# A change to a kernel

A Trainium2 kernel in raw Bass. Each change is traced through the code before it is run; then its result is given, and at the end why.

## The inputs

From the reference program:

~~~python
D_MODEL = 1024
BATCH = 1
SEQ = 1024
DEPTH = 1
GLA_HEADS = 4
GLA_DK = D_MODEL // 16
GLA_DV = D_MODEL // 8
GLA_RANK = 16
GLA_GATE_NORM = 16.0
ML_HEADS = 4
ML_DK = D_MODEL // 16
ML_DV = D_MODEL // 8
ML_CONV = 4
S5_GROUP = 16
S5_WIDTH = D_MODEL // 2
S5_GROUPS = S5_WIDTH // S5_GROUP
S5_STATE = 64
S5_DT_MIN = 0.001
S5_DT_MAX = 0.1
CHUNK = 64
FFN_HIDDEN = ((8 * D_MODEL + 767) // 768) * 256
N_BRANCH = 3
RMS_EPS = 1e-6
IN_SIZES = (
    GLA_HEADS * GLA_DK,
    GLA_HEADS * GLA_DK,
    GLA_HEADS * GLA_DV,
    GLA_RANK,
    GLA_HEADS * GLA_DV,
    ML_HEADS * ML_DK,
    ML_HEADS * ML_DK,
    ML_HEADS * ML_DV,
    ML_HEADS,
    ML_HEADS,
    ML_HEADS * ML_DV,
    S5_WIDTH,
    N_BRANCH * D_MODEL,
)
IN_DIM = sum(IN_SIZES)
DEPTH_2 = 2
MEM_LEN = 256
HEAD_DIM = 64
N_MIX_HEADS = D_MODEL // HEAD_DIM
N_MEM_HEADS = 4
N_TOK_HEADS = N_MIX_HEADS - N_MEM_HEADS
TOK_WIDTH = N_TOK_HEADS * HEAD_DIM
MEM_WIDTH = N_MEM_HEADS * HEAD_DIM
Q_LORA = 384
def setup_inputs(seed=0):
    out = dict(first_inputs(seed))
    for name, value in second_inputs(seed + 1).items():
        if name != "x":
            out[name + "_2"] = value
    return out
def setup_inputs(seed=0):
    import zlib
    import numpy as np
    out = dict(_drawn_inputs(seed))
    spreads = {}
    factors = {'ml_conv_b': 6.677,
     'ml_i_b': 7.322,
     's5_lam_re': 200.0,
     's5_glu_b': 8.0,
     'branch_gate_b': 8.0,
     'mla_q_norm_2': 8.0,
     'mla_kv_norm_2': 8.0,
     'lru_conv_b_2': 20.096,
     'lru_b_rgate_2': 64.0,
     'lru_b_igate_2': 56.961,
     'ln_g_2': 40.268,
     'ln_b_2': 21.52}
    for name, (base, spread) in spreads.items():
        noise = np.random.default_rng([zlib.crc32(name.encode()), seed]).standard_normal(out[name].shape)
        drawn = base * np.exp(spread * noise) if base else spread * noise
        out[name] = jnp.asarray(drawn.astype(out[name].dtype))
    for name, factor in factors.items():
        out[name] = (out[name] * factor).astype(out[name].dtype)
    return out
~~~

## The kernel

This version passes the check below. Parts that the changes do not touch are left out, as marked.

~~~python
import math
from contextlib import ExitStack
import numpy as np
import concourse.bass as bass
from concourse import mybir
F32 = mybir.dt.float32
F32R = mybir.dt.float32r
I32 = mybir.dt.int32
BF16 = mybir.dt.bfloat16
ACT = mybir.ActivationFunctionType
ALU = mybir.AluOpType
AX = mybir.AxisListType
P = 128
D = 1024
T = 1024
DT = D // P
HALF = 512
CH = T // P
# ... lines 19 to 30 left out
HK = FT // 2
OUT_SLOTS = 51
TOK_HEADS = 12
MEM_HEADS = 4
MEM = 256
QK = 96
# ... lines 37 to 43 left out
    at = 0
# ... lines 45 to 56 left out
    at = 0
# ... lines 58 to 64 left out
    def __init__(self, sem, n=0):
        self.sem, self.n = sem, n
    def at(self, k):
        return self.sem, self.n + k
class Link:
    def __init__(self, eng, count):
        self.eng, self.count, self.k, self.i, self.per = eng, count, 0, None, 0
# ... lines 72 to 80 left out
    def close(self, iters=1):
        if self.i is not None:
            assert self.k == self.per, (self.k, self.per)
        self.count.n += self.k * iters
class Part:
    def __init__(self, sp=None, pe=None, act=None, dve=None, pool=None):
        self.sp, self.pe, self.act, self.dve, self.pool = sp, pe, act, dve, pool
        self.left = ()
# ... lines 89 to 92 left out
        first = min(waiting, key=lambda w: w[:2])
        yield first[0]
        at = next(first[2], None)
# ... lines 96 to 100 left out
def together(programs):
    for _ in ordered(*programs):
        pass
MM = 0.231
def build(nc, a):
    ctx = ExitStack()
    with ctx:
        names = {}
        spans = []
        def sb_in(scope, name, shape, dt=F32, high=False):
# ... lines 111 to 122 left out
        def sb_over(name, shape, dt, at):
            return nc.alloc_sbuf_tensor_at(name, shape, dt, offset=at)
# ... lines 125 to 130 left out
        def split_in(scope, name, n, cols=T, high=False):
# ... lines 132 to 135 left out
        def sem_again(name):
            return spare.pop(0) if spare else sem(name)
        def over(counts):
            for count, times in counts:
                spare.append(Count(count.sem, count.n + times))
        ps = ctx.enter_context(nc.psum_tensor("ps", [P, 8, HALF], F32))
        pair = [ps[:, 2 * p:2 * p + 2, :].rearrange("p a n -> p (a n)") for p in range(4)]
# ... lines 143 to 153 left out
        def C(name, lo=0, hi=None):
            at, n = CONST[name]
            return cst[:, at + lo:at + (n if hi is None else hi)]
        ident, ones = C("ident"), C("ones")
# ... lines 158 to 206 left out
        def linear(nm, kt, rhs, plan, emit, own=None, ntok=T, split_to=None, aside=None,
                   aside_act=None):
            ktp = kt
            U = len(plan)
# ... lines 211 to 311 left out
                def _(act):
                    if aside_act is not None:
                        aside_act(act)
                    together([refilled.act(act, None)])
                    evacuate("act", act)
                @block.vector
                def _(dve):
                    if aside is not None:
                        aside(dve)
                    evacuate("dve", dve)
# ... lines 322 to 347 left out
        def token_major(chunks, cols, kt, lhs, dest, aside=None, aside_act=None):
# ... lines 349 to 354 left out
                def _(sp):
                    feed_raw(sp, None, s0, slots)
# ... lines 357 to 383 left out
                def _(dve):
                    if aside is not None:
                        aside(dve)
                    for c in range(1, chunks, 2):
                        dve.wait_ge(pe_done.sem, base + slots - 1 + c + 1)
                        dest(c, nc.vector.tensor_copy, ps[:, c, 0:cols])
                @block.gpsimd
                def _(pool):
                    for sl in range(slots):
                        rest_of_slot(pool, None, s0 + sl + RING, slots)
            pe_done.n += slots - 1 + chunks
            stream["slot"] += slots
        left = []
# ... lines 397 to 399 left out
            def on_sp(sp):
                for n in slots:
                    yield 4.0
                    if n + RAW < n_slots:
                        sp.wait_ge(w_split.sem, n + 1)
                        sp.dma_start(raw_w[:, n % RAW], a["w"][n + RAW]).then_inc(w_full[n % RAW].sem, 16)
            def on_act(act, link):
                for n in slots:
                    yield 0.2
                    round_slot(act, None, n, 0)
# ... lines 410 to 420 left out
                def _(sp):
                    together([p.sp(sp) for p in parts if p.sp])
                @block.tensor
                def _(pe):
                    together([p.pe(pe) for p in parts if p.pe])
                @block.scalar
                def _(act):
                    link = Link(act, act_own)
                    together([p.act(act, link) for p in parts if p.act])
                    link.close()
                @block.vector
                def _(dve):
                    link = Link(dve, dve_own)
                    together([p.dve(dve, link) for p in parts if p.dve])
                    link.close()
                @block.gpsimd
                def _(pool):
                    link = Link(pool, pool_own)
                    together([p.pool(pool, link) for p in parts if p.pool])
                    link.close()
# ... lines 441 to 452 left out
                    def _(sp):
                        for count in self.sems:
                            sp.wait_ge(count.sem, count.n)
# ... lines 456 to 466 left out
        PAIRS = ((4, 5), (6, 7))
# ... lines 468 to 474 left out
        def dense(at, nm, kt, rhs, plan, emit, banks, pace=1.0, store=None, jobs=None, needs=None, due=None,
                  keep=0):
# ... lines 477 to 575 left out
            def on_sp(sp):
                return ordered(fetch(sp), stores(sp)) if store else fetch(sp)
# ... lines 578 to 585 left out
        def dense_tokens(at, lhs, dest, banks, pace=1.0, store=None):
# ... lines 587 to 645 left out
            def on_sp(sp):
                return ordered(fetch(sp), stores(sp)) if store else fetch(sp)
# ... lines 648 to 653 left out
        def statistic(at, total, ready, banks, width, dg, st, root=True):
# ... lines 655 to 693 left out
            def on_act(act, link):
                yield at + 1.8
                act.wait_ge(half_stat.sem, ss)
                nc.scalar.activation(st[:, 1], st[:, 0], ACT.Sqrt).then_inc(half_root.sem, 1)
# ... lines 698 to 700 left out
        tokens = lambda h: slice(h * HALF, (h + 1) * HALF)
        LATE_HALVES = [(u, (0, 1)) for u in range(4)] + [(u, (h,)) for h in range(2) for u in range(4, 8)]
        EARLY_HALVES = [(u, (h,)) for h in range(2) for u in range(4)]
        def split_block(n, src, parts, mul=None, func=None):
# ... lines 705 to 726 left out
                def _(pool):
                    for t in range(1, n, 2):
                        rest(pool, nc.gpsimd, t)
# ... lines 730 to 737 left out
                def _(sp):
                    sp.dma_start(dst, src).then_inc(loaded.sem, 16)
                    loaded.n += 16
                    sp.wait_ge(loaded.sem, loaded.n)
# ... lines 742 to 744 left out
                def _(sp):
                    for count, dst, src in transfers:
                        sp.dma_start(dst, src).then_inc(count.sem, 16)
                        count.n += 16
# ... lines 749 to 751 left out
                def _(sp):
                    sp.wait_ge(count.sem, count.n)
        mem_k_out = nc.dram_tensor("mem_k_out", (2, 65, MEM_HEADS, MEM), F32, kind="Internal").ap()
        mem_v_out = nc.dram_tensor("mem_v_out", (2, P, MEM // P, MEM_HEADS, P), F32, kind="Internal").ap()
        kv_written = sem("mem_kv_written")
# ... lines 757 to 762 left out
        H = split_in(h_scope, "h", DT)
# ... lines 764 to 783 left out
        from_h = moving(H)
# ... lines 785 to 792 left out
        with ExitStack() as scope:
# ... lines 794 to 889 left out
                def on_sp(sp):
                    for n in range(8 + RAW, RING + 8 + RAW):
                        yield split_at[n - RAW] + 2.6
                        sp.wait_ge(w_split.sem, n - RAW + 1)
                        sp.dma_start(raw_w[:, n % RAW], a["w"][n]).then_inc(w_full[n % RAW].sem, 16)
# ... lines 895 to 1076 left out
            def emit(e, link, m, cols, tile, src):
                if m < 2:
                    return nc.scalar.activation(q[:, m, cols], src, ACT.Copy, scale=DK ** -0.5)
                if m < 4:
                    return nc.vector.tensor_copy(k_[:, m - 2, cols], src)
# ... lines 1082 to 1088 stand in the diff
            over([(silu_s, 1), (wide_s, 1), (picked, ADA_EARLY // 4), (fold_s, 1), (sq_s, 16), (acc_s, 14), (scaled_s, 16),
                  (biased_s, 8), (hi_s, 16), (lo_dve_s, 8), (lo_pool_s, 8), (ada_done, ADA_EARLY),
                  *((x, 16) for x in x_s)])
        x0_scope.close()
# ... lines 1093 to 1154 left out
                def _(dve):
                    nc.vector.memset(raw[:, :, 0:3], 0.0)
# ... lines 1157 to 1160 left out
        outbox = Outbox(box_scope, "outbox", 2)
        def gate_to_memory(at, b, outbox, banks, pace, keep=0):
# ... lines 1163 to 1168 left out
        def merge_part(at, n, b, parts, scope, outbox, banks, pace=1.0, split_to=None, jobs=None, needs=None, keep=1):
# ... lines 1170 to 1418 left out
                                                          sem("gla_state_sums"), sem("gla_states"))
            y_t, y_s, sq_s, sum_t = sem("gla_y"), sem("gla_y_taken"), sem("gla_squares"), sem("gla_sums")
# ... lines 1421 to 1593 left out
                def on_act(act, link):
                    for m in range(4):
                        yield gate.end * (m + 1) / 4 + 3.5
                        act.wait_ge(gated_s.sem, m + 1)
                        nc.scalar.activation(YP[0][:, m], Y[:, m], ACT.Copy).then_inc(hi_s.sem, 1)
# ... lines 1599 to 1622 left out
                def on_act(act, link):
                    for m, (out, *_) in enumerate(conv_places):
                        yield times[m] + 8.0
                        act.wait_ge(conv_s.sem, m + 1)
                        nc.scalar.activation(out, out, ACT.Silu).then_inc(silu_s.sem, 1)
                def on_sp(sp):
                    for m, (out, box, *_) in enumerate(conv_places):
                        yield times[m] + 9.5
                        sp.wait_ge(silu_s.sem, m + 1)
                        sp.dma_start(ml_qk_out[:, m], out).then_inc(box, 16)
# ... lines 1633 to 1655 left out
        spilled = nc.dram_tensor("spilled_sum", (P, DT, T), F32, kind="Internal").ap()
# ... lines 1657 to 1956 left out
        with ExitStack() as scope:
# ... lines 1958 to 2000 left out
            U = lambda n: 44.0 + 10.5 * n
# ... lines 2002 to 2012 left out
                def on_dve(dve, link):
                    for t in (0, 2):
                        yield 3.6 + 3.0 * t
                        rest(dve, nc.vector, t, lo_dve)
# ... lines 2017 to 2324 left out
        MP = split_in(mp_scope, "merged_parts", DT)
# ... lines 2326 to 2328 left out
                def on_act(act, link):
                    for t in range(4):
                        yield -8.0 + 1.1 * t
                        nc.scalar.activation(YP[0][:, t], Y[:, t], ACT.Copy).then_inc(y_hi_s.sem, 1)
# ... lines 2333 to 2345 left out
        H = MP
        from_h = moving(H)
# ... lines 2348 to 2352 left out
        with ExitStack() as scope:
# ... lines 2354 to 2385 left out
            H_AT = [ends[0] + 30.5, ends[1] + 33.5]
            def residual(h, ready):
                A = ends[h] + 9.0
                cols = tokens(h)
                def on_sp(sp):
                    for t in range(8):
                        yield A + 1.7 * t + 3.0
                        sp.wait_ge(*res_s.at(8 * h + t + 1))
                        sp.dma_start(spilled[:, t, cols], x1[:, t, cols]).then_inc(stored.sem, 16)
# ... lines 2395 to 2433 left out
            def normed(h, ready):
                A = H_AT[h]
# ... lines 2436 to 2503 left out
        with ExitStack() as scope:
# ... lines 2505 to 2619 left out
            def products():
# ... lines 2621 to 2709 left out
                def on_dve(dve, link):
# ... lines 2711 to 2725 left out
                    def results():
                        for g in range(WINO):
# ... lines 2728 to 2739 left out
                            tt(gate[:, tokens(1)], bank(3), copies[:, 2], ALU.add).then_inc(pre_s.sem, 1)
                            yield G(g, 6) + 0.3
# ... lines 2742 to 2755 stand in the diff
                def on_sp(sp):
# ... lines 2757 to 2785 left out
        H = tuple(sb_over(f"h2_{part}", [P, DT, T], F32R, hid_at + n * DT * T * 4) for n, part in enumerate(("hi", "lo")))
        from_h = moving(H)
        c = sb_over("latents", [P, 5, T], F32, hid_at + 2 * DT * T * 4)
        with ExitStack() as scope:
# ... lines 2790 to 2829 left out
            def half_of(j):
                p, k = steps[j]
                return (k, 12 + 2 * k, 34 + k, 45 + k, 56 + 2 * k, 78 + k, 89 + k)[p]
# ... lines 2833 to 3090 left out
                def on_dve(dve, link):
                    return ordered(scaled(dve), rest_of_dve(dve))
# ... lines 3093 to 3125 left out
                def on_act(act, link):
                    for t in range(8):
                        yield A + pace * t + 2.2
                        act.wait_ge(*res_s.at(8 * h + t + 1))
                        nc.scalar.activation(H[0][:, t, cols], X2[:, t, cols], ACT.Copy).then_inc(hi_s.sem, 1)
                return Part(on_sp, None, on_act, on_dve, on_pool)
            parts = [passes()]
            H_AT = [e + 15.0 for e in ends]
# ... lines 3134 to 3169 left out
        def attention(iters, U, dq, keys_n, scale, q_of, k_of, v_of, out_of, sfx, rounded, project=None, gating=None,
# ... lines 3171 to 3221 left out
            with ExitStack() as scope:
# ... lines 3223 to 3226 left out
                if causal:
                    neg = [q_of(0)[QK:QK + CH, b * P:(b + 1) * P].bitcast(F32R) for b in range(2)]
                    row_out = nc.dram_tensor("att_rows", (2, CH * P), F32, kind="Internal").ap()
                    row_s, row_in = sem_again("att_rows_written"), sem_again("att_rows_loaded")
                    low_s = sem_again("att_low_parts")
                def looped(eng, body):
                    if iters == 1:
                        body(None)
                    else:
# ... lines 3236 to 3242 stand in the diff
                        def _(sp):
                            together([refilled.sp(sp)])
                        @block.gpsimd
                        def _(pool):
                            together([refilled.pool(pool, None)])
                    if causal:
                        @block.sync
                        def _(sp):
# ... lines 3251 to 3254 left out
                            def to_row(u):
# ... lines 3256 to 3258 left out
                                sp.dma_start(row_out[u % 2].rearrange("(c j) -> c j", j=P), neg[u % 2].bitcast(F32)
                                             ).then_inc(row_s.sem, 16)
                                sp.wait_ge(*row_s.at(16 * (u + 1)))
                                if u:
# ... lines 3263 to 3268 stand in the diff
                                if kind == "R":
# ... lines 3270 to 3275 stand in the diff
                                project.key_low(u).then_inc(low_s.sem, 1)
# ... lines 3277 to 3297 left out
                    def _(pe):
                        def body(i):
# ... lines 3300 to 3354 left out
                            for kind, u in seq:
# ... lines 3356 to 3372 left out
                                if kind == "S":
# ... lines 3374 to 3409 left out
                                    if causal and u + 1 < U:
                                        to_rows(u + 1)
                                    weigh(mine[-1])
                        looped(pe, body)
# ... lines 3414 to 3419 stand in the diff
                            if part == "V" and u == 0:
# ... lines 3421 to 3540 left out
            pe_s.n += len(steps) * iters
            pe_o.n += len(steps) * iters
            act_p.n += len(steps) * iters
            dve_o.n += 2 * U * iters
# ... lines 3545 to 3588 stand in the diff
            sq_total = sb_in(scope, "ln_square_total", [P, T])
            dg = sb_in(scope, "ln_diag", [P, 2, 2, HALF // P, P])
# ... lines 3591 to 3593 left out
            acc_s, shift_s, pre_s, sq_s, acc2_s, sum_s, scaled_s, biased_s, hi_s, lo_dve_s, lo_pool_s = (
# ... lines 3595 to 3597 left out
            narrow_s, moment_s, mdiag_s, var_s, root_s, rdiag_s, mean_s, inverse_s, copied_s, cen_dve_s, cen_pool_s = (
                sem_again("ln_narrow"), sem_again("ln_moments"), sem_again("ln_mean_diagonal"), sem_again("ln_variance"),
                sem_again("ln_root"), sem_again("ln_inverse_diagonal"), sem_again("ln_mean_spread"),
# ... lines 3601 to 3608 stand in the diff
            out = dense(0.0, 8, 8, moving(z_parts), ["dve"] * 8, emit, PAIRS, jobs=LATE_HALVES, needs=needs)
            ends = [out.job_end[(7, (h,))] for h in range(2)]
            E3 = out.job_end[(3, (0, 1))]
            def shift():
                def on_dve(dve, link):
# ... lines 3614 to 3620 left out
                    for n, m in enumerate((4, 5, 6, 7, 0, 1, 2, 3)):
                        yield E3 + 5.0 + 1.3 * n
                        if n == 0:
                            dve.wait_ge(*shift_s.at(1))
                        nc.vector.scalar_tensor_tensor(x[:, m], pair[0], -1.0 / (4 * P * (ALPHA if m >= 4 else 1.0)), x[:, m],
                                                       ALU.mult, ALU.add).then_inc(pre_s.sem, 1)
                def on_pe(pe):
                    yield E3 + 4.0
                    pe.wait_ge(*acc_s.at(3))
                    for h in range(2):
                        mm = nc.tensor.matmul(ps[:, h], ones, total[:, tokens(h)], start=True, stop=True)
# ... lines 3632 to 3730 left out
                def on_sp(sp):
                    for t in range(8):
                        yield A + 1.3 * t + 3.0
                        sp.wait_ge(*biased_s.at(8 * h + t + 1))
                        sp.dma_start(kept[:, t, cols], x[:, t, cols]).then_inc(stored.sem, 16)
# ... lines 3736 to 3776 left out
            used = [(acc_s, 3), (shift_s, 1), (pre_s, 8), (sq_s, 16), (acc2_s, 14), (sum_s, 6), (scaled_s, 16), (biased_s, 16),
                    (narrow_s, 2), (moment_s, 2), (mdiag_s, 2), (var_s, 2), (root_s, 2), (rdiag_s, 2), (mean_s, 2),
# ... lines 3779 to 3789 stand in the diff
                    nc.vector.tensor_tensor(lo[:, m], z[:, m], hi[:, m].bitcast(F32), ALU.subtract).then_inc(lo_s.sem, 1)
            def on_act(act, link):
                for n, m in enumerate(tiles):
                    yield -2.5 + 2.0 * n
                    act.wait_ge(*gated_s.at(first + n + 1))
                    nc.scalar.activation(hi[:, m], z[:, m], ACT.Copy).then_inc(hi_s.sem, 1)
            return Part(None, None, on_act, on_dve)
# ... lines 3797 to 3803 left out
        closing_out = nc.dram_tensor("closing_gate", (P, DT, T), F32, kind="Internal").ap()
        mem_z_out = nc.dram_tensor("mem_heads", (P, 2, T), F32, kind="Internal").ap()
        mem_rows_out = nc.dram_tensor("mem_maxima", (MEM_HEADS * CH, P), F32, kind="Internal").ap()
        mem_z_s = sem_again("mem_heads_written")
        with ExitStack() as scope:
# ... lines 3809 to 3842 left out
            with ExitStack() as s2:
# ... lines 3844 to 3872 left out
                first = dense(0.0, 4, 8, from_h, ["act", "dve", "act", "act"], emit, PAIRS)
# ... lines 3874 to 3880 stand in the diff
                        for t in tiles:
                            yield at + 1.6 * (t - tiles[0])
                            if t == 4:
                                act.wait_ge(act_free.sem, first.freed[0])
# ... lines 3885 to 3928 left out
                    sem_again("mem_k_loaded"), sem_again("mem_v_loaded"), sem_again("mem_rounded"), sem_again("mem_scored"),
# ... lines 3930 to 3934 left out
                def memory_heads(A, S, pace, ready):
# ... lines 3936 to 4009 left out
                    def on_dve(dve, link):
# ... lines 4011 to 4020 left out
                        for u in range(MEM_HEADS):
                            mine = slice(64 * (u % 2), 64 * (u % 2) + 64)
                            other = slice(64 - 64 * (u % 2), 128 - 64 * (u % 2))
                            for t in range(2):
                                yield X(4 * u + 2 * t + 3) + 1.0
                                dve.wait_ge(*sum_s.at(4 * u + 2 * t + 2))
                                link(nc.vector.reciprocal(rec[mine], ps[other, 4 + t]))
                                nc.vector.tensor_tensor(qm[0:64, u, tokens(t)], ps[mine, 4 + t], rec[mine], ALU.mult
                                                        ).then_inc(made_s.sem, 1)
                                dve.wait_ge(*made_s.at(2 * u + t + 1))
# ... lines 4031 to 4037 stand in the diff
                      (taken_s, 8), (neg_s, 1), (row_s, 16), (row_in, 16), (score_s, 16), (exp_s, 16), (sum_s, 16),
                      (made_s, 8)])
                s3.close()
                rope_scope.close()
                h_scope.close()
                Z = sb_in(z_scope, "z", [P, DT, T], high=True)
# ... lines 4044 to 4144 left out
        pairs_scope = ctx.enter_context(ExitStack())
        g_mem = sb_in(lru_scope, "lru_closing_mem", [P, 2, T], high=True)
        qm_pairs = sb_in(pairs_scope, "lru_qm_pairs", [P, 2, T], high=True)
        from_h = moving(H)
        with ExitStack() as scope:
            X3 = sb_in(scope, "x3", [P, DT, T])
# ... lines 4151 to 4157 stand in the diff
                return nc.scalar.activation(g_mem[:, m - 2, cols], src, ACT.Silu)
            early = dense(ready_at[0] + 6.0, 4, 8, from_h, ["act"] * 4, emit, PAIRS, jobs=EARLY_HALVES, needs=there,
                          due=[at + 6.0 for at in ready_at], keep=1)
            def kept(sp):
# ... lines 4162 to 4167 left out
        with ExitStack() as scope:
            Z = sb_in(z_scope, "z", [P, DT, T])
            z_at = spans[-1][0]
            z_hi = sb_in(z_scope, "z_hi", [P, DT, T], F32R)
            zhi_at = spans[-1][0]
            z_lo = sb_over("z_lo", [P, DT, T], F32R, z_at)
            r, ig = (sb_over(name, [P, 2, T], F32, zhi_at + n * 2 * T * 4) for n, name in enumerate(("lru_r", "lru_i")))
            gw = sb_over("lru_gate_w", [P, 2 * SLOT, P], F32, zhi_at + 4 * T * 4)
# ... lines 4176 to 4186 stand in the diff
            def emit(e, link, m, cols, tile, src):
# ... lines 4188 to 4190 left out
            inputs = dense(0.0, 6, 8, from_h, ["act"] * 6, emit, PAIRS)
            JOB = inputs.end / 6
            conv_at = [JOB * (t + 1) + 8.5 for t in range(6)]
            C0 = inputs.end
            R_END = conv_at[5] + 2.0 + 17.0
            def emit(e, link, m, cols, tile, src):
# ... lines 4197 to 4203 stand in the diff
                def on_sp(sp):
                    yield -1.0
                    for j in range(2):
                        sp.dma_start(gw[:, SLOT * j:SLOT * (j + 1)].rearrange("p t m -> p (t m)"), a["lru_gates"][j]
                                     ).then_inc(gw_s.sem, 16)
# ... lines 4209 to 4221 left out
                def on_act(act, link):
# ... lines 4223 to 4226 left out
                    for t in range(6):
# ... lines 4228 to 4231 left out
                        nc.scalar.activation(r[:, t % 2], pair[0], ACT.Sigmoid, bias=V("b_r", t)).then_inc(r_s.sem, 1)
                        yield G[t] + 4.2
                        act.wait_ge(*gates_t.at(2 * t + 2))
                        nc.scalar.activation(ig[:, t % 2], pair[1], ACT.Sigmoid, bias=V("b_i", t)).then_inc(i_s.sem, 1)
                        yield G[t] + 5.5
# ... lines 4237 to 4243 stand in the diff
                def on_pool(pool, link):
                    for t in range(6):
                        yield G[t] + 6.0
                        pool.wait_ge(*i_s.at(t + 1))
                        nc.gpsimd.tensor_tensor(ig[:, t % 2], ig[:, t % 2], xc[:, t % 2], ALU.mult).then_inc(in_s.sem, 1)
                def on_dve(dve, link):
# ... lines 4250 to 4275 left out
                    def decay():
                        for t in range(6):
                            yield G[t] + 4.0
                            dve.wait_ge(*r_s.at(t + 1))
                            nc.vector.tensor_scalar(r[:, t % 2], r[:, t % 2], sp_[:, 1, t:t + 1], None, ALU.mult
                                                    ).then_inc(log_s.sem, 1)
# ... lines 4282 to 4288 stand in the diff
                                                           ).then_inc(one_s.sem, 1)
# ... lines 4290 to 4298 left out
            def gating():
# ... lines 4300 to 4312 left out
                def on_act(act, link):
                    for m in range(6):
                        yield max(at[m] + 3.5, R_END + 0.3 * m)
                        if m == 0:
                            act.wait_ge(*z_s.at(6))
                            act.wait_ge(*gates_t.at(12))
# ... lines 4319 to 4342 stand in the diff
    out = np.zeros((ktp or kt, P, P), np.float32)
# ... lines 4344 to 4357 left out
    tiles = [t for h in halves for t in h]
# ... lines 4359 to 4374 left out
    at, parts = 0, []
# ... lines 4376 to 4381 left out
    for layer in range(2):
# ... lines 4383 to 4421 left out
        at, n = VEC[name]
# ... lines 4423 to 4443 left out
        at, n = CONST[name]
# ... lines 4445 to 4471 left out
        tiles = np.stack(tiles).reshape(-1, SLOT, P, P)
# ... lines 4473 to 4500 left out
~~~

## The check

Each version is built for the chip and then run in the instruction-level simulator with its race detector on. The run must end, and the outputs must be finite and agree with the reference within bounds. A version can fail by a data race, a semaphore race, a deadlock, NaN or inf, wrong values, a read of memory that it has not written, or a refusal by the build. The simulator fills memory that was never written with NaN and refuses most reads of bytes that still belong to an earlier tile.

## Change 1, to the kernel above

~~~diff
--- before.py
+++ after.py
@@ -1082,7 +1082,7 @@
                 return nc.scalar.activation(small[:, cols], src[0:68], ACT.Copy)
             heads_in = dense(H0, 5, 8, from_h, ["act", "act", "dve", "dve", "act"], emit, PAIRS,
                              jobs=[(u, (h,)) for h in range(2) for u in range(4)] + [(4, (0, 1))], needs=there,
-                             due={0: H0, 1: max(H0, FOLDED + 16.0)})
+                             due={0: H0, 1: max(H0, FOLDED + 16.0)}, keep=1)
             side_by_side(modulation(), first_slots(), squares(), *parts, heads_in)
             kv_written.n += 64
             over([(mem_s, 16), (mem_hi, 8), (mem_lo, 8), (one_s, 2), (kv_t, 8), (k_taken, 4), (v_taken, 4)])
@@ -2742,14 +2742,14 @@
                             dve.wait_ge(*prod_t.at(7 * g + 6))
                             dve.wait_ge(*box_free(tile))
                             tt(out[:, tokens(1)], bank(0), copies[:, 1], ALU.add).then_inc(up_s.sem, 1)
+                            nc.vector.tensor_copy(out[:, tokens(0)], bank(0)).then_inc(up_s.sem, 1)
                             dve.wait_ge(*silu_s.at(2 * g + 2))
                             dve.wait_ge(*up_s.at(4 * g + 1))
                             tt(out[:, tokens(1)], out[:, tokens(1)], gate[:, tokens(1)], ALU.mult).then_inc(made_s.sem, 1)
                             yield G(g + 1) + 0.3
                             dve.wait_ge(*prod_t.at(7 * g + 7))
-                            nc.vector.tensor_copy(out[:, tokens(0)], bank(2)).then_inc(up_s.sem, 1)
                             dve.wait_ge(*up_s.at(4 * g + 2))
-                            tt(out[:, tokens(0)], bank(0), out[:, tokens(0)], ALU.subtract).then_inc(up_s.sem, 2)
+                            tt(out[:, tokens(0)], out[:, tokens(0)], bank(2), ALU.subtract).then_inc(up_s.sem, 2)
                             dve.wait_ge(*up_s.at(4 * g + 4))
                             tt(out[:, tokens(0)], out[:, tokens(0)], gate[:, tokens(0)], ALU.mult).then_inc(made_s.sem, 1)
                     return ordered(sums(), results())
@@ -3236,7 +3236,6 @@
                         with eng.Fori(0, iters, 1) as i:
                             body(i)
                 refilled = refill()
-                assert not (causal and left)
                 with nc.Block() as block:
                     if not causal:
                         @block.sync
@@ -3263,6 +3262,7 @@
                                     sp.wait_ge(*row_in.at(16 * u))
                                 sp.dma_start(project.row(u), row_out[u % 2:u % 2 + 1]).then_inc(row_in.sem, 16)
                             opening.loads(sp)
+                            together([refilled.sp(sp)])
                             for kind, u in seq:
                                 if kind == "P" and u < 2 or kind == "R" and u >= 2:
                                     feed(u)
@@ -3270,6 +3270,7 @@
                                     to_row(u)
                         @block.gpsimd
                         def _(pool):
+                            together([refilled.pool(pool, None)])
                             opening.emptied(pool)
                             def key_low(u):
                                 pool.wait_ge(act_free.sem, b_e["act"] + after["act"][at[("K", u, 0)]])
@@ -3414,6 +3415,7 @@
                     @block.scalar
                     def _(act):
                         if causal:
+                            together([refilled.act(act, None)])
                             opening.emptied(act)
                         def take_part(i, part, u):
                             j = at[(part, u, 0)]
@@ -3545,44 +3547,6 @@
             if causal:
                 stream["slot"] += U * iters
                 over([(row_s, 16 * U), (row_in, 16 * U), (low_s, 2 * U)])
-        def memory_branch(layer, qm, Z, pairs=None, behind=(), pairs_scope=None):
-            with ExitStack() as scope:
-                km = sb_in(scope, "mem_k", [65, MEM_HEADS, MEM])
-                vm = sb_in(scope, "mem_v", [P, MEM // P, MEM_HEADS, P])
-                qr = sb_in(scope, "mem_q_rounded", [64, MEM_HEADS, T], F32R)
-                kr = sb_in(scope, "mem_k_rounded", [64, MEM_HEADS, MEM], F32R)
-                k_in, v_in = sem_again("mem_k_loaded"), sem_again("mem_v_loaded")
-                with nc.Block() as block:
-                    @block.sync
-                    def _(sp):
-                        sp.wait_ge(kv_written.sem, kv_written.n)
-                        sp.dma_start(km[:], mem_k_out[layer]).then_inc(k_in.sem, 16)
-                        sp.dma_start(vm[:], mem_v_out[layer]).then_inc(v_in.sem, 16)
-                        for count, dst, src in behind:
-                            sp.dma_start(dst, src).then_inc(count.sem, 16)
-                            count.n += 16
-                        sp.wait_ge(*v_in.at(16))
-                    @block.scalar
-                    def _(act):
-                        for u in (0, 2):
-                            nc.scalar.activation(qr[:, u], pairs[0:64, u // 2] if pairs else qm[0:64, u], ACT.Copy)
-                            if pairs:
-                                nc.scalar.activation(qm[0:64, u], pairs[0:64, u // 2], ACT.Copy)
-                        act.wait_ge(*k_in.at(16))
-                        nc.scalar.activation(kr[:], km[0:64], ACT.Copy)
-                    @block.vector
-                    def _(dve):
-                        for u in (1, 3):
-                            nc.vector.tensor_copy(qr[:, u], pairs[64:128, u // 2] if pairs else qm[0:64, u])
-                            if pairs:
-                                nc.vector.tensor_copy(qm[0:64, u], pairs[64:128, u // 2])
-                over([(k_in, 16), (v_in, 16)])
-                if pairs:
-                    pairs_scope.close()
-                attention(1, MEM_HEADS, 64, MEM, 0.125, lambda u: qm[:, u], lambda u: km[:, u],
-                          lambda u, s: vm[:, s, u],
-                          lambda i, u: Z[64 * (u % 2):64 * (u % 2) + 64, 6 + u // 2], f"_m{layer}",
-                          lambda u: (qr[:, u], kr[:, u]))
         def closing_norm(layer, z_parts, x, x_loaded, needs, kept, split, scope):
             sq = sb_in(scope, "ln_sq", [P, 2, HALF])
             total = sb_in(scope, "ln_total", [P, T])
@@ -3601,8 +3565,8 @@
                 sem_again("ln_inverse_spread"), sem_again("ln_mean_copied"), sem_again("ln_centered_dve"),
                 sem_again("ln_centered_pool"))
             def emit(e, link, m, cols, tile, src):
-                if m == 0:
-                    link.eng.wait_ge(*x_loaded)
+                if m in x_loaded and cols.start == 0:
+                    link.eng.wait_ge(*x_loaded[m])
                 if m >= 4:
                     link.eng.wait_ge(*pre_s.at(m - 3))
                 return nc.vector.scalar_tensor_tensor(x[:, m, cols], x[:, m, cols], ALPHA, src, ALU.mult, ALU.add)
@@ -3779,11 +3743,11 @@
                     (inverse_s, 2), (copied_s, 2), (cen_dve_s, 8), (cen_pool_s, 8)]
             return parts, ready_at, there, used + ([(hi_s, 16), (lo_dve_s, 8), (lo_pool_s, 8)] if split else
                                                    [(hi_s, 0), (lo_dve_s, 0), (lo_pool_s, 0)])
-        def last_products(tiles, z, g, hi, lo, gated_s, hi_s, lo_s, first):
+        def last_products(tiles, z, g, hi, lo, gated_s, hi_s, lo_s, first, made=None):
             def on_dve(dve, link):
                 for n, m in enumerate(tiles):
                     yield -4.0 + 2.0 * n
-                    nc.vector.tensor_tensor(z[:, m], z[:, m], g(m), ALU.mult).then_inc(gated_s.sem, 1)
+                    nc.vector.tensor_tensor(z[:, m], made(m) if made else z[:, m], g(m), ALU.mult).then_inc(gated_s.sem, 1)
                 for n, m in enumerate(tiles):
                     yield -1.0 + 1.0 * n
                     dve.wait_ge(*hi_s.at(first + n + 1))
@@ -3874,7 +3838,7 @@
                 def emit(e, link, m, cols, tile, src):
                     return nc.scalar.activation(tile, src, ACT.Silu)
                 closing = dense(first.end, 8, 8, from_h, ["act"] * 8, emit, (6, 7), 1.33,
-                                (outbox, lambda m: closing_out[:, m]))
+                                (outbox, lambda m: closing_out[:, m]), keep=1)
                 def latent_norm(at, tiles, weight, banks, spread):
                     n = len(tiles)
                     def on_act(act, link):
@@ -4031,7 +3995,7 @@
                     return Part(on_sp, on_pe, on_act, on_dve)
                 free_now = [lo_s.at(5), app_s.at(5), mean.done, (act_free.sem, first.freed[3]), (dve_free.sem, first.freed[1])]
                 side_by_side(first, closing, Part(None, None, rope_sines, rope), *parts,
-                             memory_heads(64.0, 86.0, 4.4, free_now))
+                             memory_heads(64.0, 86.0, 4.1, free_now))
                 mem_z_s.n += 64
                 emptied = [(count.sem, count.n) for count in outbox.sems] + [(mem_z_s.sem, mem_z_s.n)]
                 over([(sq_s, 5), (acc_s, 3), (app_s, 5), (hi_s, 5), (lo_s, 5), (km_s, 16), (vm_s, 16), (qk_s, 4), (max_s, 9),
@@ -4151,7 +4115,7 @@
             x3_s = sem_again("x3_loaded")
             begin([(x3_s, X3[:], spilled)])
             parts, ready_at, there, used = closing_norm(
-                0, H, X3, (x3_s.sem, x3_s.n), lambda k, h: [lo_s.at(8)] if k == 5 else [], spilled, H, scope)
+                0, H, X3, {0: (x3_s.sem, x3_s.n)}, lambda k, h: [lo_s.at(8)] if k == 5 else [], spilled, H, scope)
             def emit(e, link, m, cols, tile, src):
                 if m < 2:
                     return nc.scalar.activation(qm_pairs[:, m, cols], src, ACT.Copy)
@@ -4176,11 +4140,12 @@
             gr = sb_over("lru_closing", [P, 2, T], F32, zhi_at + 6 * T * 4)
             xc_scope = scope.enter_context(ExitStack())
             raw = sb_in(xc_scope, "lru_raw", [P, 2, 3 + T])
+            raw_at = spans[-1][0]
             xc = sb_in(xc_scope, "lru_xc", [P, 2, T])
             sp_ = sb_in(xc_scope, "lru_sp", [P, 4, 6])
             gw_s, conv_s, gates_t, r_s, i_s = (sem_again("lru_gate_w"), sem_again("lru_conv"), sem_again("lru_gates"),
                                                sem_again("lru_r"), sem_again("lru_i"))
-            lam_s, soft_s, log_s, tanh_s, exp_s, in_s, one_s, sqrt_s, z_s = (
+            lam_s, soft_s, log_s, tanh_s, decayed_s, in_s, one_s, sqrt_s, z_s = (
                 sem_again("lru_lam"), sem_again("lru_softplus"), sem_again("lru_log"), sem_again("lru_tanh"),
                 sem_again("lru_exp"), sem_again("lru_input"), sem_again("lru_one"), sem_again("lru_sqrt"), sem_again("lru_z"))
             gated_s, hi_s, lo_s = sem_again("lru_gated"), sem_again("lru_z_hi"), sem_again("lru_z_lo")
@@ -4197,7 +4162,7 @@
                 if m >= 2:
                     link.eng.wait_ge(*gated_s.at(m - 1))
                 return nc.scalar.activation(gr[:, m % 2], src, ACT.Silu)
-            closing = dense(C0, 6, 8, from_h, ["act"] * 6, emit, PAIRS, keep=1)
+            closing = dense(C0, 6, 8, from_h, ["act"] * 6, emit, PAIRS, 1.36, keep=1)
             closing_in = closing.freed
             def recurrence():
                 G = [at + 2.0 for at in conv_at]
@@ -4237,7 +4202,7 @@
                         act.wait_ge(*log_s.at(t + 1))
                         nc.scalar.activation(Z[:, t], r[:, t % 2], ACT.Tanh).then_inc(tanh_s.sem, 1)
                         act.wait_ge(*tanh_s.at(t + 1))
-                        nc.scalar.activation(r[:, t % 2], r[:, t % 2], ACT.Exp).then_inc(exp_s.sem, 1)
+                        nc.scalar.activation(r[:, t % 2], r[:, t % 2], ACT.Exp).then_inc(decayed_s.sem, 1)
                         yield G[t] + 12.5
                         act.wait_ge(*one_s.at(t + 1))
                         nc.scalar.activation(Z[:, t], Z[:, t], ACT.Sqrt, scale=-1.0).then_inc(sqrt_s.sem, 1)
@@ -4282,7 +4247,7 @@
                     def share():
                         for t in range(6):
                             yield G[t] + 10.0
-                            dve.wait_ge(*exp_s.at(t + 1))
+                            dve.wait_ge(*decayed_s.at(t + 1))
                             dve.wait_ge(*in_s.at(t + 1))
                             link(tt(xc[:, t % 2], r[:, t % 2], r[:, t % 2], ALU.mult))
                             nc.vector.scalar_tensor_tensor(Z[:, t], xc[:, t % 2], 1.0, Z[:, t], ALU.add, ALU.mult
@@ -4319,24 +4284,146 @@
                         act.wait_ge(*gated_s.at(m + 1))
                         nc.scalar.activation(z_hi[:, m], Z[:, m], ACT.Copy).then_inc(hi_s.sem, 1)
                 return Part(None, None, on_act, lambda dve, link: ordered(gated(dve), rest(dve)))
-            side_by_side(inputs, recurrence(), closing, gating())
+            p_sum = sb_over("lru_mem_p", [P, 4, HALF], F32, raw_at)
+            rec = sb_over("lru_mem_rec", [P, HALF], F32, raw_at + 8 * T)
+            rows = sb_over("lru_mem_rows", [MEM_HEADS, T], F32R, raw_at + 10 * T)
+            pick_row = sb_over("lru_mem_pick", [MEM_HEADS, MEM_HEADS, P], F32R, raw_at + 14 * T)
+            mx = sb_in(xc_scope, "lru_mem_max", [P, MEM_HEADS, CH])
+            neg = sb_in(xc_scope, "lru_mem_max_rows", [MEM_HEADS * CH, P], F32R)
+            km = sb_over("lru_mem_k", [P, 2, MEM], F32, z_at + 24 * T)
+            k_short = sb_over("lru_mem_k_rounded", [P, 2, MEM], F32R, z_at + 26 * T)
+            vm = sb_over("lru_mem_v", [P, MEM // P, MEM_HEADS, P], F32, z_at + 28 * T)
+            q_short = sb_over("lru_mem_q_rounded", [P, 2, T], F32R, zhi_at + 16 * T)
+            km_s, vm_s, qk_s, max_s, taken_s, neg_s, row_s, row_in, pick_s = (
+                sem_again("lru_mem_k_loaded"), sem_again("lru_mem_v_loaded"), sem_again("lru_mem_rounded"),
+                sem_again("lru_mem_scored"), sem_again("lru_mem_max_taken"), sem_again("lru_mem_max_negated"),
+                sem_again("lru_mem_rows_written"), sem_again("lru_mem_rows_loaded"), sem_again("lru_mem_pick"))
+            score_s, exp_s, sum_s, made_s = (sem_again("lru_mem_scores"), sem_again("lru_mem_weights"),
+                                             sem_again("lru_mem_sums"), sem_again("lru_mem_heads_made"))
+            steps = [(u, t, c) for u in range(MEM_HEADS) for t in range(2) for c in range(2)]
+            half_of = lambda u: slice(64 * (u % 2), 64 * (u % 2) + 64)
+            def memory_heads(A, S, pace):
+                X = lambda n: S + pace * n
+                def on_sp(sp):
+                    yield 2.0
+                    sp.wait_ge(kv_written.sem, kv_written.n)
+                    for o in range(2):
+                        sp.dma_start(km[64 * o:64 * o + 64],
+                                     mem_k_out[1][0:64].rearrange("p (g o) k -> p g o k", o=2)[:, :, o]).then_inc(km_s.sem, 16)
+                    sp.dma_start(vm[:], mem_v_out[1]).then_inc(vm_s.sem, 16)
+                    yield A + 17.5
+                    sp.wait_ge(*neg_s.at(1))
+                    sp.dma_start(mem_rows_out, neg[:].bitcast(F32)).then_inc(row_s.sem, 16)
+                    sp.wait_ge(*row_s.at(16))
+                    sp.wait_ge(*one_s.at(6))
+                    sp.dma_start(rows[:].bitcast(F32), mem_rows_out.rearrange("(u c) j -> u (c j)", u=MEM_HEADS)
+                                 ).then_inc(row_in.sem, 16)
+                def on_act(act, link):
+                    yield A - 0.5
+                    act.wait_ge(*km_s.at(32))
+                    nc.scalar.activation(k_short[:].rearrange("p g k -> p (g k)"), km[:].rearrange("p g k -> p (g k)"), ACT.Copy)
+                    act.wait_ge(*gates_t.at(12))
+                    nc.scalar.activation(q_short[:, 0], qm_pairs[:, 0], ACT.Copy).then_inc(qk_s.sem, 1)
+                    yield A + 4.0
+                    nc.scalar.activation(q_short[:, 1], qm_pairs[:, 1], ACT.Copy).then_inc(qk_s.sem, 1)
+                    for n in range(len(steps)):
+                        yield X(n) + 1.0
+                        act.wait_ge(*score_s.at(n + 1))
+                        if n == 0:
+                            act.wait_ge(*one_s.at(6))
+                        if n >= 4:
+                            act.wait_ge(*sum_s.at(n - 3))
+                        nc.scalar.activation(p_sum[:, n % 4], ps[:, n % 2], ACT.Exp, scale=0.125).then_inc(exp_s.sem, 1)
+                def on_pe(pe):
+                    for u in range(MEM_HEADS):
+                        yield A + 3.2 * u + 1.5
+                        pe.wait_ge(*qk_s.at(u // 2 + 1))
+                        if u == 0:
+                            pe.wait_ge(*r_s.at(6))
+                            pe.wait_ge(*i_s.at(6))
+                        for b in range(2):
+                            if u:
+                                pe.wait_ge(*taken_s.at(2 * u + b - 1))
+                            for j in range(4):
+                                mm = nc.tensor.matmul(pair[b][:, j * MEM:(j + 1) * MEM],
+                                                      q_short[half_of(u), u // 2, (4 * b + j) * P:(4 * b + j + 1) * P],
+                                                      k_short[half_of(u), u // 2], start=True, stop=True)
+                            mm.then_inc(max_s.sem, 1)
+                    yield A + 15.5
+                    pe.wait_ge(*taken_s.at(8))
+                    nc.tensor.matmul(ps[0:MEM_HEADS * CH, 2, 0:P], mx[:].rearrange("p u c -> p (u c)"), ident, start=True,
+                                     stop=True).then_inc(max_s.sem, 1)
+                    def weigh(n):
+                        u, t, c = steps[n]
+                        pe.wait_ge(*exp_s.at(n + 1))
+                        if c == 0 and n >= 4:
+                            pe.wait_ge(*made_s.at(2 * u + t - 1))
+                        nc.tensor.matmul(ps[:, 2 + t], vm[:, c, u], p_sum[:, n % 4], start=(c == 0), stop=(c == 1)
+                                         ).then_inc(sum_s.sem, 1)
+                    for n, (u, t, c) in enumerate(steps):
+                        yield X(n)
+                        if n == 0:
+                            pe.wait_ge(*row_in.at(16))
+                            pe.wait_ge(*pick_s.at(1))
+                            pe.wait_ge(*vm_s.at(16))
+                        if n >= 2:
+                            pe.wait_ge(*exp_s.at(n - 1))
+                        nc.tensor.matmul(ps[:, n % 2], km[half_of(u), u // 2, c * P:(c + 1) * P],
+                                         qm_pairs[half_of(u), u // 2, tokens(t)], start=True, stop=False)
+                        nc.tensor.matmul(ps[:, n % 2], pick_row[:, u], rows[:, tokens(t)], start=False, stop=True
+                                         ).then_inc(score_s.sem, 1)
+                        if n >= 2:
+                            weigh(n - 2)
+                    for n in range(len(steps) - 2, len(steps)):
+                        yield X(n + 2)
+                        weigh(n)
+                def on_dve(dve, link):
+                    for u in range(MEM_HEADS):
+                        for b in range(2):
+                            yield A + 3.2 * u + 2.5 + 1.2 * b
+                            dve.wait_ge(*max_s.at(2 * u + b + 1))
+                            nc.vector.tensor_reduce(mx[:, u, 4 * b:4 * b + 4], pair[b].rearrange("p (j k) -> p j k", k=MEM),
+                                                    AX.X, ALU.max).then_inc(taken_s.sem, 1)
+                    yield A + 16.0
+                    dve.wait_ge(*max_s.at(9))
+                    nc.vector.tensor_scalar(neg[:], ps[0:MEM_HEADS * CH, 2, 0:P], -1.0, None, ALU.mult
+                                            ).then_inc(neg_s.sem, 1)
+                    dve.wait_ge(*one_s.at(6))
+                    for u in range(MEM_HEADS):
+                        ins = nc.vector.tensor_scalar(pick_row[:, u], ones[0:MEM_HEADS], ident[0:MEM_HEADS, u:u + 1], None, ALU.mult)
+                    ins.then_inc(pick_s.sem, 1)
+                    for u in range(MEM_HEADS):
+                        mine, other = half_of(u), half_of(u + 1)
+                        for t in range(2):
+                            yield X(4 * u + 2 * t + 3) + 1.0
+                            dve.wait_ge(*sum_s.at(4 * u + 2 * t + 2))
+                            link(nc.vector.reciprocal(rec[mine], ps[other, 2 + t]))
+                            nc.vector.tensor_tensor(qm_pairs[mine, u // 2, tokens(t)], ps[mine, 2 + t], rec[mine], ALU.mult
+                                                    ).then_inc(made_s.sem, 1)
+                            dve.wait_ge(*made_s.at(2 * u + t + 1))
+                return Part(on_sp, on_pe, on_act, on_dve)
+            side_by_side(inputs, recurrence(), closing, gating(), memory_heads(conv_at[5] + 9.0, conv_at[5] + 9.0 + 26.0, 2.6))
             over([(gw_s, 32), (conv_s, 6), (gates_t, 12), (r_s, 6), (i_s, 6), (lam_s, 1), (soft_s, 1), (log_s, 6),
-                  (tanh_s, 6), (exp_s, 6), (in_s, 6), (one_s, 6), (sqrt_s, 6), (z_s, 6)])
+                  (tanh_s, 6), (decayed_s, 6), (in_s, 6), (one_s, 6), (sqrt_s, 6), (z_s, 6)])
+            over([(km_s, 32), (vm_s, 16), (qk_s, 2), (max_s, 9), (taken_s, 8), (neg_s, 1), (row_s, 16), (row_in, 16), (pick_s, 1),
+                  (score_s, 16), (exp_s, 16), (sum_s, 16), (made_s, 8)])
             xc_scope.close()
             z0_scope.close()
             g_scope.close()
             X3 = sb_in(scope, "x3", [P, DT, T], high=True)
-            x3_s = sem_again("x3_loaded")
-            with ExitStack() as s2:
-                qm = sb_in(s2, "lru_qm", [65, MEM_HEADS, T])
-                memory_branch(1, qm, Z, qm_pairs, [(x3_s, X3[:], spilled)], pairs_scope)
-            parts, *_ = closing_norm(1, (z_hi, z_lo), X3, (x3_s.sem, x3_s.n),
+            x3_parts = ((0, 1), (1, 2), (2, 4), (4, 8))
+            x3_s = [sem_again(f"x3_loaded{n}") for n in range(4)]
+            def load_x3(sp):
+                yield -5.0
+                for count, (lo, hi) in zip(x3_s, x3_parts):
+                    sp.dma_start(X3[:, lo:hi], spilled[:, lo:hi]).then_inc(count.sem, 16)
+            parts, *_ = closing_norm(1, (z_hi, z_lo), X3, {lo: count.at(16) for count, (lo, hi) in zip(x3_s, x3_parts)},
                                      lambda k, h: [lo_s.at(k + 1)] if k >= 6 else [], a["out"], None, scope)
             def kept(sp):
                 yield 200.0
                 sp.wait_ge(stored.sem, stored.n)
-            side_by_side(last_products((6, 7), Z, lambda m: g_mem[:, m - 6], z_hi, z_lo, gated_s, hi_s, lo_s, 6), *parts,
-                         Part(kept))
+            side_by_side(Part(load_x3), last_products((6, 7), Z, lambda m: g_mem[:, m - 6], z_hi, z_lo, gated_s, hi_s, lo_s, 6,
+                                                      lambda m: qm_pairs[:, m - 6]), *parts, Part(kept))
 def _tiles(w, ktp=None, at=0):
     k, m = w.shape
     kt = k // P
~~~

### Trace

1. Diff in order.
 - `heads_in` and `closing` (MLA) gain `keep=1`.
 - In `results()`, the copy into `out[:, tokens(0)]` moves up and takes bank(0) instead of bank(2); the subtract takes bank(2).
 - Causal attention loses `assert not (causal and left)` and runs `refilled` on sp, pool and act.
 - `memory_branch` goes.
 - `closing_norm` takes a dict `x_loaded`, waited in `emit` per tile.
 - `last_products` gains `made`.
 - Layer-0 memory pace becomes 4.1, and the layer-0 norm passes `{0: ...}`.
 - `exp_s` is renamed `decayed_s`; LRU `closing` gets pace 1.36.
 - A new LRU `memory_heads` uses banks 0-3 and overlays on raw, xc, Z tiles 6-7 and the gate weights.
 - X3 is loaded in four parts on four semaphores inside the last `side_by_side`.

2. `results()`. Does the subtract still compute bank(0) - bank(2)? The copy puts bank(0) in `out[:, tokens(0)]` after `prod_t` 7g+6, and after `box_free(tile)`. The subtract then takes `out - bank(2)` after 7g+7. up_s for g=0: add 1, copy 2, subtract 4; for g=1: 5, 6, 8. The wait for 4g+1 now follows two increments, but both come from VectorE, whose queue the Trainium skill gives as strict FIFO, so the first is the add's. The subtract has one PSUM input. PE's reuse waits are left out; bank(0) is now read earlier than before.

3. Refill in causal attention. With `keep=1` some slots may be left; act, pool and sp now run `refilled` before their own work. `refilled.act` rounds slots whose raw loads were already issued, and sp issues further loads after `w_split`. The body of `refill` is left out in part; the printed lines show no cycle.

4. Removed `memory_branch`. The waits that go are `kv_written`, `k_in`, `v_in`, and those for X3 placed through `behind`. The new `on_sp` has `sp.wait_ge(kv_written.sem, kv_written.n)`, and `km_s` 32 and `vm_s` 16 are waited by act and PE. In the removed code X3 had one semaphore for all eight tiles, waited by `emit` at m=0. The replacement is examined in step 9.

5. New memory overlays. Z takes 32T bytes: km 24T-26T, k_short 26T-28T, vm 28T-32T, just tiles 6 and 7, which the six recurrence tiles do not use. p_sum (8T) lies on raw. rec, rows and pick_row run from raw_at+8T to +16T, over raw's last 24 bytes and xc. Act waits `one_s.at(6)` before p_sum, sp before rows, DVE before pick_row. `one_s` 6 follows the last printed use of xc in `share`, which itself waits `in_s`. q_short lies at 16T of z_hi, over the gate weights; act waits `gates_t.at(12)` first.

6. Does `z_hi[:, 4]`, written by gating, land on q_short while PE still reads it? The write waits `gated_s.at(5)`. That increment is on DVE, placed after closing job 4, whereas DVE's reductions run to A+13.3 and `neg` at A+16. With inputs at roughly 11 a job, A is near 84 and job 4 ends past 140. DVE has by then waited `max_s.at(9)`, hence every q_short read is over. The exact `at` list is left out, but the margin is wide.

7. PSUM loops. PE at u=0 waits `r_s` 6 and `i_s` 6, so banks 0-3 are drained. u=1, b=0 waits taken 1; u=3, b=1 waits taken 6. Scores: n=2 waits exp 1, n=15 waits exp 14. p_sum: act n=4 waits sum 1, n=15 waits sum 12. Weigh n=4 waits made 1, n=12 (u=3, t=0) waits made 5, the previous user of bank 2. Each wait's producer has an earlier time in the interleaving, so no cycle shows. qm_pairs is overwritten after `sum_s.at(4u+2t+2)`, which follows both scores of that half.

8. For odd u the score group mixes partitions 64-127 (km) with 0-3 (pick_row) into one bank. The Trainium skill's PSUM page says different row tiles may not access one bank at the same time. These are two consecutive PE instructions; whether the simulator models that overlap is not shown. This remains a side risk.

9. X3 parts. `x3_parts = ((0, 1), (1, 2), (2, 4), (4, 8))`, so the dict has keys 0, 1, 2, 4. `emit` waits only where `m in x_loaded and cols.start == 0`. Tile 0 waits part 0, tile 1 part 1, tile 2 part 2 (tile 3 follows), tile 4 part 3. Is `emit(4)` the first access to tile 4? `shift()`'s on_dve runs `for n, m in enumerate((4, 5, 6, 7, 0, 1, 2, 3))` with `scalar_tensor_tensor(x[:, m], pair[0], ..., x[:, m], ...).then_inc(pre_s.sem, 1)`. `emit` for m>=4 has `link.eng.wait_ge(*pre_s.at(m - 3))`, so emit(4) cannot go on until the shift has read and rewritten x[:, 4]. The factor `1/ALPHA if m >= 4` says the same: those tiles are shifted before they are scaled.

10. What orders that shift after the DMA of tiles 4-7? Its own printed wait is `dve.wait_ge(*shift_s.at(1))`. That comes from PE after `acc_s.at(3)`, sums whose count fits tiles 0-3. emit(0..3), earlier on DVE, waited only parts 0-2. Part 3 is issued on the same sp queue, later; the Trainium skill's DMA page says completion is not FIFO per issuing engine and that only the full completion semaphore shows landing. So parts 0-2 arriving says nothing of part 3. Lines 3614-3620 are left out but unchanged; a `wait_ge(*x_loaded)` there would no longer fit the dict, so the printed rewiring gives no such wait.

11. Layer 0 is unaffected: `{0: (x3_s.sem, x3_s.n)}` covers all of X3 at m=0. Layer 1 has the gap. The loads start at -5 and the shift comes after E3+5, so the bytes probably land first and the values would be right; the missing order is still there on every run.

12. `last_products`: `made(m)` reads qm_pairs, finished in the previous block, and writes z tiles 6-7, whose km/vm overlay is dead. No conflict.

13. Weighing: the new memory heads are well guarded, with the row-tile mix a lesser doubt. The decisive fault is the DVE shift on X3 tile 4, which nothing orders after the fourth DMA; its only wait sits in emit(4), which comes after that shift. The forecast is a data race between that DMA's write and DVE's access.

Verdict before the run: it fails with a data race (chance of passing: 9 in 100).

### Result

The version failed with a data race.

~~~text
RaceCondition: Single-core race (core 0)
READ(x3_sb2_23411) without proper synchronization with prior op WRITE(x3_sb2_23411) that updates gla_state_sums to 41, but this READ only waited on gla_state_sums >= 25. The prior op is SDMA packets on HWDGE queue of SP (qSPDynamicHW) engines 0,1,2,3,4,5,6,7,8,9,10,11,12,13,14,15 (#572 on engine 0).
Prior Instruction I-23425 :  SP DMACopy out=[dt.float32@x3_sb2_23411_set+4096:[[8192, 128], [1, 4096]]] in=[dt.float32@spilled_sum_set+4096:[[8192, 128], [1, 4096]]] queue=qSPDynamicHW mode=Copy oob_is_err=True cce_op=AluOpType.bypass single_packet=False ant_dge_precooked=True  update:S[gla_state_sums]+=16
Current Instruction I-24042 : DVE TensorScalarPtr wait:S[gla_y]>=25 out=[dt.float32@x3_sb2_23411_set+4096:[[8192, 128], [1, 1024]]] in=[dt.float32@ps_set:[[4096, 128], [1, 1024]], -0.0013810679320049755, dt.float32@x3_sb2_23411_set+4096:[[8192, 128], [1, 1024]]] op0=AluOpType.mult reverse0=False op1=AluOpType.add reverse1=False apply_transpose=False is_tensor_scalar_addr=False is_scalar_tensor_tensor=True is_tensor_tensor_scan=False negate_second_output=False  update:S[gla_y_taken]++1
~~~

## Trying a fix

Step 10 found this. SP's write at +4096, 4096 long, is the fourth x3 part and takes gla_state_sums from 25 to 41; DVE's I-24042 is the shift of tile 4, whose printed wait is gla_y >= 25, that is shift_s. The shift itself needs the 41.

~~~diff
--- before.py
+++ after.py
@@ -3587,4 +3587,6 @@
                         if n == 0:
                             dve.wait_ge(*shift_s.at(1))
+                            if 4 in x_loaded:
+                                dve.wait_ge(*x_loaded[4])
                         nc.vector.scalar_tensor_tensor(x[:, m], pair[0], -1.0 / (4 * P * (ALPHA if m >= 4 else 1.0)), x[:, m],
                                                        ALU.mult, ALU.add).then_inc(pre_s.sem, 1)
~~~

DVE now waits for the full count of the fourth part before it shifts tile 4, and tiles 5 to 7 follow on the same queue. Layer 0 has no key 4 and keeps its single wait. SP issues that load without waiting for DVE, so no cycle arises, and no count changes. The remaining risk is a later fault in `last_products` or in values from the new memory heads, neither of which shows in the printed lines. Chance of passing: 86 in 100.

The patched version passed the check.

The pass confirms that the missing wait was the only fault that the check finds here; the patched version was not run on a chip. The patch cures the fault: DVE now takes the full count of the fourth part before the shift. The four-part split stays, and layer 0 keeps its single wait. The wait for key 4 in `emit` is now redundant in layer 1, because the shift before it on DVE has already waited.

## Why change 1 failed

The deciding rule comes from the Trainium skill's DMA page: completion is not FIFO per issuing engine, and only the full semaphore increment shows that data landed. Before the change, `emit` at `m == 0`, earlier on the same DVE queue, waited for the whole of X3, so the shift needed no wait of its own. A chip is exposed too: a late load would be read stale and then overwrite the shifted tile.

The trace in hindsight. Steps 9 and 10 decided it, and they hold.

Step 4 is false in "and those for X3 placed through `behind`": the `behind` loop holds only `sp.dma_start` and a count update, with no wait; X3's wait was in `emit`. Step 3 is off in "before their own work" for sp, which runs `refilled` after `opening.loads(sp)`.

Step 6 rested on left-out times ("roughly 11 a job"), step 3 on `refill`, which is left out in part, and step 11's "probably land first" is a guess that no run tested. Step 10's reading of `acc_s` as sums of tiles 0-3 rests on left-out lines.

The lines that step 8 doubts are also in the patched version; its pass shows that the check accepts them and settles nothing about a chip. The pass likewise shows no fault, for the check, in the code that steps 2 to 7 examine.

To carry over. When one load is split into parts with a semaphore each, find the first access to every part on each engine that touches it, including helpers that visit tiles in another order. That access has to be ordered after the part has landed in full, for example by a wait for its full count, its own or one before it. A wait placed at a later use of that part does not guard an earlier one.
